# A change to a kernel

A Trainium2 kernel in raw Bass. Each change is traced through the code before it is run; then its result is given, and at the end why.

## The inputs

From the reference program:

~~~python
D_MODEL = 1024
BATCH = 1
SEQ = 256
DEPTH = 1
DEC_BATCH = 8
DEC_SEQ = 4
PAST_LEN = 2048
PAGE_SIZE = 128
D_MIX = D_MODEL
GLA_WIDTH = D_MIX // 2
GLA_HEADS = 4
GLA_DV = GLA_WIDTH // GLA_HEADS
GLA_KDIM = GLA_WIDTH // 2
GLA_DK = GLA_KDIM // GLA_HEADS
GLA_LOWRANK = 16
GLA_NORMALIZER = 16.0
HGRN_WIDTH = D_MIX - GLA_WIDTH
HGRN_EXPAND = 128
HGRN_HEADS = HGRN_WIDTH // HGRN_EXPAND
HGRN_DK = HGRN_EXPAND
HGRN_FDIM = HGRN_HEADS * HGRN_DK
HGRN_DV = HGRN_WIDTH // HGRN_HEADS
D_IN = 2 * GLA_KDIM + 2 * GLA_WIDTH + GLA_LOWRANK + 2 * HGRN_FDIM + 2 * HGRN_WIDTH
CHUNK = 64
N_EXPERTS = 32
TOP_K = 4
D_FF = D_MODEL
SWIGLU_LIMIT = 7.0
SWIGLU_ALPHA = 1.702
MOE_BLOCK = 128
PLE_DIM = 256
EPS = 1e-6
kernel_name = 'hymba_gla_hgrn2_moe_ple_step'
_drawn_inputs = setup_inputs
def setup_inputs(seed: int = 0) -> dict:
    key = jax.random.key(seed)
    ks = jax.random.split(key, 25)
    f32 = jnp.float32
    def nrm(k, shape, scale):
        return jax.random.normal(k, shape, f32) * scale
    return {
        'x_prompt': nrm(ks[0], (BATCH, SEQ, D_MODEL), 1.0),
        'x_sample': nrm(ks[1], (DEC_BATCH, DEC_SEQ, D_MODEL), 1.0),
        'p_prompt': nrm(ks[2], (DEPTH, BATCH, SEQ, PLE_DIM), 1.0),
        'p_sample': nrm(ks[3], (DEPTH, DEC_BATCH, DEC_SEQ, PLE_DIM), 1.0),
        'state_gla': nrm(ks[4], (DEPTH, DEC_BATCH, GLA_HEADS, GLA_DK, GLA_DV), 0.5),
        'state_hgrn': nrm(ks[5], (DEPTH, DEC_BATCH, HGRN_HEADS, HGRN_DK, HGRN_DV), 0.5),
        'g_mix': 1.0 + nrm(ks[6], (DEPTH, D_MODEL), 0.1),
        'w_in': nrm(ks[7], (DEPTH, D_MODEL, D_IN), D_MODEL ** -0.5),
        'w_gk2': nrm(ks[8], (DEPTH, GLA_LOWRANK, GLA_KDIM), GLA_LOWRANK ** -0.5),
        'b_gk2': nrm(ks[9], (DEPTH, GLA_KDIM), 0.1),
        'gn_gla': 1.0 + nrm(ks[10], (DEPTH, GLA_DV), 0.1),
        'lb_logits': nrm(ks[11], (DEPTH + 1, HGRN_FDIM), 0.1),
        'gn_hgrn': 1.0 + nrm(ks[12], (DEPTH, HGRN_DV), 0.1),
        'w_out': nrm(ks[13], (DEPTH, D_MIX, D_MODEL), D_MIX ** -0.5),
        'g_ffn': 1.0 + nrm(ks[14], (DEPTH, D_MODEL), 0.1),
        'w_router': nrm(ks[15], (DEPTH, D_MODEL, N_EXPERTS), D_MODEL ** -0.5),
        'b_router': nrm(ks[16], (DEPTH, N_EXPERTS), 0.01),
        'w_gu': nrm(ks[17], (DEPTH, N_EXPERTS, D_MODEL, 2 * D_FF), D_MODEL ** -0.5),
        'b_gu': nrm(ks[18], (DEPTH, N_EXPERTS, 2 * D_FF), 0.02),
        'w_dn': nrm(ks[19], (DEPTH, N_EXPERTS, D_FF, D_MODEL), D_FF ** -0.5),
        'b_dn': nrm(ks[20], (DEPTH, N_EXPERTS, D_MODEL), 0.02),
        'g_ple': 1.0 + nrm(ks[21], (DEPTH, D_MODEL), 0.1),
        'w_ple_gate': nrm(ks[22], (DEPTH, D_MODEL, D_MODEL), D_MODEL ** -0.5),
        'w_ple_proj': nrm(ks[23], (DEPTH, PLE_DIM, D_MODEL), PLE_DIM ** -0.5),
        'g_final': 1.0 + nrm(ks[24], (D_MODEL,), 0.1),
    }
def setup_inputs(seed=0):
    import zlib
    import numpy as np
    out = dict(_drawn_inputs(seed))
    spreads = {}
    factors = {'b_gu': 6.013, 'b_dn': 6.925, 'g_ple': 3.56}
    for name, (base, spread) in spreads.items():
        noise = np.random.default_rng([zlib.crc32(name.encode()), seed]).standard_normal(out[name].shape)
        drawn = base * np.exp(spread * noise) if base else spread * noise
        out[name] = __import__('jax').numpy.asarray(drawn.astype(out[name].dtype))
    for name, factor in factors.items():
        out[name] = (out[name] * factor).astype(out[name].dtype)
    return out
~~~

## The kernel

This version passes the check below. Parts that the changes do not touch are left out, as marked.

~~~python
from contextlib import ExitStack
import concourse.bass as bass
from concourse import mybir
F32 = mybir.dt.float32
I32 = mybir.dt.int32
U32 = mybir.dt.uint32
ALU = mybir.AluOpType
ACT = mybir.ActivationFunctionType
AX_X = mybir.AxisListType.X
P = 128
BANK = 512
EPS = 1e-6
# ... lines 13 to 20 left out
    def add(self, ins):
        self.n += 1
        ins.then_inc(self.sem, 1)
    def wait(self):
        self.eng.wait_ge(self.sem, self.base + self.n)
def build(nc, io, out):
    D = io["x_prompt"].shape[2]
    L = io["x_prompt"].shape[1]
    SB, SL = io["x_sample"].shape[:2]
    S = SB * SL
    T = L + S
    E = io["w_router"].shape[2]
    FF = io["w_dn"].shape[2]
# ... lines 34 to 37 left out
    KD = D // P
    KF = FF // P
    TT = L // P
    NT = TT + 1
# ... lines 42 to 44 left out
    KU = PAIRS + HH
# ... lines 46 to 64 left out
    GU_UNITS, DN_UNITS = KD // 2, 2
    UNITS = GU_UNITS + DN_UNITS
    ROWS_GU, ROWS_DN = D // P // GU_UNITS, FF // P // DN_UNITS
    UCOLS = ROWS_GU * 2 * FF
    UHALF = UCOLS // 2
    assert UCOLS == ROWS_DN * D and ROWS_GU == 2 and ROWS_DN == 4 and UHALF == 2 * FF
    with ExitStack() as ctx:
# ... lines 72 to 122 left out
        hT = sb("hT", [P, KD, T])
# ... lines 124 to 146 left out
        squares = tok[:].rearrange("p t d -> p (t d)")[:, 0:KD * T].rearrange("p (c t) -> p c t", t=T)
# ... lines 148 to 156 left out
        ones = sb("ones", [P, P])
# ... lines 158 to 199 left out
        memb = sb("memb", [P, NT, E])
        rankp = sb("rankp", [P, NT, E])
        cnt_f = sb("cnt_f", [1, E + 1])
# ... lines 203 to 205 left out
        ps = ctx.enter_context(nc.psum_tensor("ps", [P, 8, BANK], F32))
# ... lines 207 to 225 left out
        sq_ready = sem("sq_ready")
# ... lines 227 to 239 left out
        chain = sem("chain")
# ... lines 241 to 263 left out
        state_loaded = [sem(f"state_loaded{u}") for u in range(KU)]
# ... lines 265 to 281 left out
        pp_copied = sem("pp_copied")
# ... lines 283 to 285 left out
        h3_ready = sem("h3_ready")
        fin_ready = sem("fin_ready")
        xn_done = sem("xn_done")
        xn_copied = sem("xn_copied")
# ... lines 290 to 294 left out
        rank_done = sem("rank_done")
# ... lines 296 to 315 left out
        rows_added = sem("rows_added")
# ... lines 317 to 345 left out
        SQ_LAST = SQ0 + KD + KD // 2
        SUM_BANK = (7, 0, 7)
        P_BANK = (0, 1, 5, 0, 1, 0, 1, 0)
        O_BANK = (2, 3, 2, 3, 2, 3, 2, 3)
        O_SUMS = (4, 0)
        XN_BANK = (2, 6, 4)
        RANK_BANK = 3
        CB_BANK = (6, 7, 4, 5)
        LAST_BANK = (0, 6, 2, 4)
        XG_BANK = (2, 3, 6, 7)
        PAIRS_E = E // 2
        BIAS_PAIR = PAIRS_E // 2
        HALF_Q = QUAD // 2
# ... lines 359 to 362 left out
        CB_ALL = (PAIRS_E - 1) * (KD // 2)
        U_ALL = E * UNITS
        def unit_src(e, c):
            if c < GU_UNITS:
                n = ROWS_GU * P
                return io["w_gu"][0, e, c * n:(c + 1) * n, :].rearrange("(p k) n -> p (k n)", k=ROWS_GU)
            c, n = c - GU_UNITS, ROWS_DN * P
            return io["w_dn"][0, e, c * n:(c + 1) * n, :].rearrange("(p k) n -> p (k n)", k=ROWS_DN)
        V_SLOT, H_ONCE, S_ONCE = range(UNITS, UNITS + 3)
        places = [ring[:, c * UCOLS:(c + 1) * UCOLS] for c in range(UNITS)] + [late_pair[:], blk[:, 0:UCOLS]]
        slots = [(v[:, 0:UHALF], v[:, UHALF:UCOLS]) for v in places]
        slots.append((s0[:].rearrange("p i b v -> p (i b v)"), acc[:].rearrange("p c t -> p (c t)")[:, 0:UHALF]))
        place_loaded = u_loaded[0:UNITS + 1] + [w_loaded[0], state_loaded[0]]
        earlier_loads = {V_SLOT: 1, H_ONCE: NG + 1, S_ONCE: 1}
        FIRST = (3, 4, 5, H_ONCE, 0, 1, 2, V_SLOT, S_ONCE)
# ... lines 378 to 384 stand in the diff
            ORDER += [(e - 1, c) for c in range(GU_UNITS, UNITS)]
        nth = {ec: u for u, ec in enumerate(ORDER)}
        def used(e, c):
            return nth[e, c] + 1
        slot_of, before, turn = [], [], []
        queue = [(i, None) for i in FIRST]
        for u in range(U_ALL):
            i, prev = queue.pop(0)
            turn.append(slot_of.count(i) + 1 + earlier_loads.get(i, 0))
            slot_of.append(i)
# ... lines 395 to 397 left out
        last_use = {i: u for u, i in enumerate(slot_of)}
        pg_slots = [slots[i][k] for i in sorted(range(UNITS), key=lambda i: last_use[i])[0:2] for k in range(2)]
        pg_last = [last_use[i] for i in sorted(range(UNITS), key=lambda i: last_use[i])[0:2] for k in range(2)]
        ple_turn = [NG + 2, NG + 1, NG + 1, NG + 1]
        def weights(e, c, k):
            return slots[slot_of[nth[e, c]]][k]
        def wait_weights(eng, e, c):
            u = nth[e, c]
            eng.wait_ge(place_loaded[slot_of[u]], 16 * turn[u])
            if slot_of[u] == S_ONCE:
                eng.wait_ge(state_loaded[1], 16 * 2)
# ... lines 409 to 411 left out
        def overflow_blocks(eng, most, body, after=None):
# ... lines 413 to 434 left out
        def _(sp):
# ... lines 436 to 447 left out
            def load_state(u):
                sp.dma_start(states[u], state_dram(io["state_gla"], io["state_hgrn"], u)).then_inc(state_loaded[u], 16)
# ... lines 450 to 478 left out
            def load_first(u):
                (e, c), i = ORDER[u], slot_of[u]
                if i == S_ONCE:
                    sp.dma_start(slots[i][0], unit_src(e, c)[:, 0:UHALF]).then_inc(state_loaded[0], 16)
                    sp.dma_start(slots[i][1], unit_src(e, c)[:, UHALF:UCOLS]).then_inc(state_loaded[1], 16)
                else:
                    sp.dma_start(places[i], unit_src(e, c)).then_inc(place_loaded[i], 16)
# ... lines 486 to 488 left out
            for i in LOADS:
# ... lines 490 to 500 left out
                if i == V_SLOT:
                    sp.wait_ge(h_done, KD)
                load_first(FIRST.index(i))
# ... lines 504 to 510 stand in the diff
                    .then_inc(w_loaded[c], 16)
            for c in range(KD // 2):
                sp.wait_ge(u_used, pg_last[c] + 1)
                load_ple(c)
            most = most_rows(sp)
            def load_block(n, e, j):
                sp.wait_ge(u_used, U_ALL)
# ... lines 518 to 520 left out
                for c in range(UNITS):
                    sp.dma_start(places[c], unit_src(e, c)).then_inc(u_loaded[c], 16)
# ... lines 523 to 527 left out
            def store_half(t, half):
                sp.wait_ge(out_copied[t], half + 1)
                sp.dma_start(out[0][0, t * P:(t + 1) * P, half * BANK:(half + 1) * BANK], tok[:, t, half * BANK:(half + 1) * BANK]) \
# ... lines 531 to 534 left out
            sp.wait_ge(out_copied[TT], 2)
            sp.dma_start(out[1].rearrange("b l d -> (b l) d"), tok[0:S, TT, :]).then_inc(out_stored, 16)
            sp.wait_ge(out_stored, 16 * 5)
        @block.gpsimd
        def _(pool):
            lk = Links(pool, pool_link)
            lk.add(pool.memset(ident[:], 0.0))
            lk.add(pool.memset(ones[:], 1.0))
# ... lines 543 to 545 left out
            pool.affine_select(out=upper[:], in_=ones[:], compare_op=ALU.is_gt, fill=0.0, base=0,
# ... lines 547 to 564 left out
            lk.add(pool.affine_select(out=maskf[0:32, P:P + 32], in_=ones[0:32, 0:32], compare_op=ALU.is_ge, fill=0.0,
# ... lines 566 to 593 left out
            for i in range(2):
                pool.tensor_tensor(vmask[:, i], v_smp[:, i].unsqueeze(1).to_broadcast([P, SB, P]),
                                   smask[:].unsqueeze(2).to_broadcast([P, SB, P]), ALU.mult).then_inc(vm_ready, 1)
            pool.wait_ge(ss_ready, 2)
            pool.memset(tok[32:64, TT, :], 0.0).then_inc(tok_zeroed, 1)
            pool.wait_ge(tok_zeroed, 1)
            pool.memset(tok[64:P, TT, :], 0.0).then_inc(tok_zeroed, 1)
        @block.scalar
        def _(act):
            lk = Links(act, act_link)
            act.dma_start(tok[:, 1, :], io["x_prompt"][0, P:2 * P, :]).then_inc(x_loaded, 16)
            act.dma_start(tok[0:S, TT, :], io["x_sample"].rearrange("b l d -> (b l) d")).then_inc(x_loaded, 16)
            load_vec_rows(act, VEC_PARTS[4:])
            for c in range(KD):
                act.wait_ge(xg0_ready, c + 1)
                act.copy(hT[:, c, :], ps[:, c, 0:T]).then_inc(xT_copied, 1)
                if c == 0:
                    act.wait_ge(gk2_zeroed, 2)
                    act.dma_start(r1w[:, :, 0:RANK], io["w_in"][0, :, c_r1:c_r1 + RANK].rearrange("(c p) n -> p c n", p=P)) \
                        .then_inc(r1w_loaded, 16)
# ... lines 614 to 620 stand in the diff
                lk.wait()
                act.activation(rinv[to], lnbuf[to], ACT.Exp, scale=-0.5).then_inc(rinv_ready, 1)
            act.wait_ge(xT_copied, KD)
            for c in (0, 4):
                act.activation(squares[:, c:c + 4, :], hT[:, c:c + 4, :], ACT.Square).then_inc(sq_ready, 1)
            act.dma_start(w_rt[:], io["w_router"][0].rearrange("(c p) n -> p c n", p=P)).then_inc(small_loaded, 16)
            act.dma_start(b_rt[:], io["b_router"][0:1, :].to_broadcast([P, E])).then_inc(small_loaded, 16)
            act.dma_start(p_tok[:, 0:TT, :], io["p_prompt"][0, 0].rearrange("(t p) d -> p t d", p=P)).then_inc(ple_loaded, 16)
            act.dma_start(p_tok[0:S, TT, :], io["p_sample"][0].rearrange("b l d -> (b l) d")).then_inc(ple_loaded, 16)
# ... lines 630 to 639 left out
            act.activation(gs[:, 2], gs[:, 2], ACT.Ln, bias=ones[:, 0:1], scale=1.0).then_inc(gs_exp, 1)
# ... lines 641 to 671 left out
            def heads_rinv(i):
                act.preload_act_table_set("natural_log_exp_and_others")
# ... lines 674 to 678 left out
            def copy_heads(*heads):
                for h in heads:
                    act.wait_ge(o_done, h + 1)
                    act.copy(o_raw[:, h, :], ps[:, O_BANK[h], 0:T]).then_inc(o_copied, 1)
                    act.activation(osq[:, h, :], ps[:, O_BANK[h], 0:T], ACT.Square).then_inc(osq_ready, 1)
# ... lines 684 to 692 left out
            for c in range(KD):
                act.wait_ge(h_ready, c + 1)
                act.activation(squares[:, c, :], hT[:, c, :], ACT.Square).then_inc(sq_ready, 1)
            inv_rms(1)
            act.wait_ge(rc_done, 1)
            act.copy(rcol[:, 0:TT], ps[:, 0, 0:TT * P:P]).then_inc(rc_copied, 1)
            act.copy(rcol[0:S, TT:NT], ps[0:S, 0, TT * P:TT * P + 1]).then_inc(rc_copied, 1)
            act.wait_ge(rc_copied, 2)
            for t, (t0, n) in enumerate(tiles):
                act.wait_ge(xn_done, t + 1)
                act.activation(tok[0:n, t, :].rearrange("n (j k p) -> n j k p", k=ROWS_GU, p=P),
                               ps[0:n, XN_BANK[t]:XN_BANK[t] + 2, :].rearrange("p b n -> p (b n)")
                               .rearrange("n (j p k) -> n j k p", k=ROWS_GU, p=P), ACT.Copy,
                               scale=rcol[0:n, t:t + 1]).then_inc(xn_copied, 1)
# ... lines 707 to 709 left out
            def copy_gathered(g, j):
                act.wait_ge(xg_done, gathered(g, j))
                n = HALF_Q if g == 0 else QUAD
                bank = XG_BANK[j] if g == 0 else 2
# ... lines 714 to 719 left out
            def copy_rows(e):
                act.wait_ge(u_used, used(e, UNITS - 1))
                to = y2[e // 2 % 2][(e % 2) * SLOTS:(e % 2 + 1) * SLOTS]
                for half in range(2 if e < E - 1 else 1):
                    act.copy(to[:, half * BANK:(half + 1) * BANK], ps[half * SLOTS:(half + 1) * SLOTS, 5, :]).then_inc(yr_copied, 1)
# ... lines 725 to 731 stand in the diff
                act.wait_ge(gate_ready, e + 1)
                act.activation(sbuf, gbuf, ACT.Sigmoid, scale=SWIGLU_ALPHA).then_inc(sigm_ready, 1)
                if e == 0:
# ... lines 735 to 770 left out
            def closing():
                for c in range(KD // 2):
                    act.wait_ge(rows_added, CB_ALL + c + 1)
                    act.activation(squares[:, 2 * c:2 * c + 2, :], hT[:, 2 * c:2 * c + 2, :], ACT.Square).then_inc(sq_ready, 1)
                inv_rms(2)
                act.preload_act_table_set("sigmoid_and_others")
# ... lines 777 to 784 stand in the diff
                lk.add(act.activation(rcol[0:S, TT:NT], ps[0:S, 1, TT:NT], ACT.Ln, bias=eps[0:S, 0:1], scale=1.0 / D))
                lk.wait()
                act.activation(rcol[:, 0:TT], rcol[:, 0:TT], ACT.Exp, scale=-0.5).then_inc(rinv_ready, 1)
                act.activation(rcol[0:S, TT:NT], rcol[0:S, TT:NT], ACT.Exp, scale=-0.5).then_inc(rinv_ready, 1)
                act.wait_ge(rinv_ready, 5)
                act.wait_ge(rc_done, 2)
                for half in range(2):
                    act.activation(tok[:, 0, half * BANK:(half + 1) * BANK], ps[:, 6 + half, :], ACT.Copy, scale=rcol[:, 0:1]) \
                        .then_inc(out_copied[0], 1)
                act.activation(tok[0:S, TT, 0:BANK], ps[0:S, 4, :], ACT.Copy, scale=rcol[0:S, TT:NT]).then_inc(out_copied[TT], 1)
# ... lines 795 to 804 left out
        def _(pe):
            def mm(o, lhsT, rhs, start, stop):
                return pe.matmul(o, lhsT, rhs, start=start, stop=stop, skip_group_check=True)
# ... lines 808 to 810 left out
            def keep_busy(bank, n):
                for i in range(n):
                    mm(ps[:, bank, BANK - P:BANK], ident[:], ident[:], True, True)
            keep_busy(KD - 1, 9)
# ... lines 815 to 820 left out
            keep_busy(KD - 1, 3)
            pe.wait_ge(x_loaded, 32)
            for c in range(KD):
# ... lines 824 to 827 left out
                turn_x(c, TT).then_inc(xT_done, 1)
# ... lines 829 to 831 left out
            def project_chunk(j, a, base=0):
                for c in range(KD):
                    if a is acc and j == 0:
                        pe.wait_ge(xg0_ready, c + 1)
                    ins = mm(ps[:, base + j, 0:T], wst[:, j, c, :], a[:, c, :], c == 0, c == KD - 1)
                ins.then_inc(z_done, 1)
            for j in range(G):
# ... lines 839 to 841 left out
                if j == 1:
                    pe.wait_ge(consts_ready, 2)
                    pe.wait_ge(sq_summed, 1)
                    mm(ps[:, SUM_BANK[0], 0:T], ones[:], squares[:, 0, :], True, True).then_inc(ss_ready, 1)
                if j == G - 2:
# ... lines 847 to 849 left out
                    for c in range(KD):
                        q = slice((c % 4) * 32, (c % 4 + 1) * 32)
                        ins = mm(ps[q, 7, 0:T], r1w[:, c, :], aT[:, c, :], c < 4, c >= 4)
                    ins.then_inc(r1_done, 1)
            pe.wait_ge(r1_copied, 1)
            for u in range(PAIRS):
                ins = mm(ps[:, 5 + u, 0:T], gk2[:, u * P:(u + 1) * P], r1T[:], True, True)
# ... lines 857 to 902 left out
            for h in range(HEADS):
# ... lines 904 to 911 left out
                mm(ps[r, b, L:T], e_k[:, u, L:T], q[:, L:T], True, True).then_inc(att_done, 1)
# ... lines 913 to 933 left out
            for i in range(2):
                for h in range(4 * i, 4 * i + 4):
                    pe.wait_ge(state_loaded[unit(h)], 16)
# ... lines 937 to 942 left out
            def head_out(h):
# ... lines 944 to 950 left out
                mm(ps[:, b, L:T], smp[:, h // 4, :], ident[:, (h % 4) * S:(h % 4 + 1) * S], False, True).then_inc(o_done, 1)
# ... lines 952 to 957 left out
            def head_sums(i):
                for h in range(4 * i, 4 * i + 4):
                    pe.wait_ge(osq_ready, h + 1)
                    pe.wait_ge(o_copied, h + 1)
                    mm(ps[:, O_SUMS[i] + h % 4, 0:T], ones[:], osq[:, h, :], True, True).then_inc(oss_ready, 1)
# ... lines 963 to 996 left out
            def halves(bank, lhsT, rhs0, rhs1, start, stop):
                mm(ps[0:SLOTS, bank, :], lhsT, rhs0, start, stop)
                return mm(ps[SLOTS:P, bank, :], lhsT, rhs1, start, stop)
            def stream_chunk(c):
                pe.wait_ge(sq_ready, SQ0 + c + 1)
                pe.wait_ge(xg_ready, c + 1)
                ins = mm(ps[E:2 * E, SUM_BANK[1], 0:T], ones[:, 0:E], squares[:, c, :], c == 0, c == KD - 1)
                if c == KD - 1:
                    ins.then_inc(ss_ready, 1)
                ins = mm(ps[0:E, 1, 0:T], w_rt[:, c, :], aT[:, c, :], c == 0, c == KD - 1)
# ... lines 1007 to 1014 left out
            def project_out(c, h0, h1):
                for h in range(h0, h1):
                    if c == 0:
                        pe.wait_ge(o_ready, h + 1)
                    ins = mm(ps[:, out_bank(c), 0:T], out_weights(c, h), acc[:, h, :], h == 0, h == HEADS - 1)
                return ins
            def rows_chunk(c, t):
                t0, n = tiles[t]
                return pe.transpose(ps[0:n, XN_BANK[t] + c // 4, (c % 4) * P:(c % 4 + 1) * P], aT[:, c, t0:t0 + n], ident[:])
# ... lines 1024 to 1030 left out
            for c in range(4, KD):
# ... lines 1032 to 1037 left out
                for k in chunks:
                    for t in range(TT):
                        rows_chunk(k, t)
            stream_chunk(KD - 1)
# ... lines 1042 to 1050 stand in the diff
            ins.then_inc(lg_done, 1)
            pe.wait_ge(rinv_ready, 2)
# ... lines 1053 to 1058 stand in the diff
                    for half in range(2):
                        mm(ps[half * SLOTS:(half + 1) * SLOTS, b, :], ehot[r], bgu[r, half * BANK:(half + 1) * BANK],
                           True, False)
            def bias(e):
# ... lines 1063 to 1071 left out
            pe.wait_ge(xn_copied, 1)
            keep_busy(XN_BANK[0], 3)
            pe.wait_ge(memb_ready, 1)
            for t, (t0, n) in enumerate(tiles):
# ... lines 1076 to 1082 stand in the diff
            keep_busy(XN_BANK[0], 6)
            pe.wait_ge(xn_copied, NT)
            pe.wait_ge(tok_zeroed, 2)
            pe.wait_ge(rows_zeroed, 1)
            def gather_chunk(g, c):
                j = c // 2
                if c % 2 == 0:
                    if g:
                        pe.wait_ge(xs_copied, gathered(g, j) - 1)
                    if j == 0 and g:
                        pe.wait_ge(sel_ready, sel_made(g))
                    if j == 1 and g == 0:
                        pe.wait_ge(cnt_ready, 1)
                bank = XG_BANK[j] if g == 0 else 2
                n = HALF_Q if g == 0 else QUAD
                w = n * SLOTS
                for t in range(NT):
                    if g == 0 and c == 0:
                        pe.wait_ge(sel_ready, t + 1)
                    ins = mm(ps[:, bank, (c % 2) * w:(c % 2 + 1) * w], tok[:, t, c * P:(c + 1) * P],
# ... lines 1103 to 1105 left out
            def gather_second(i):
# ... lines 1107 to 1109 left out
                for c in range(4):
                    for t in range(NT):
                        ins = mm(ps[:, 2, c * w:(c + 1) * w], tok[:, t, (4 * i + c) * P:(4 * i + c + 1) * P],
                                 sel[:, t, HALF_Q:QUAD].rearrange("p x s -> p (x s)"), t == 0, t == NT - 1)
                ins.then_inc(xg_done, 1)
            def combine(p, c, bank):
                ins = mm(ps[:, bank, 0:T], y2[p % 2][:, c * P:(c + 1) * P], selT[:], True, p != BIAS_PAIR)
                if p == BIAS_PAIR:
                    if c == 2:
                        pe.wait_ge(gateT_copied, 1)
                    ins = mm(ps[:, bank, 0:T], b_dn[:, c * P:(c + 1) * P], gateT, False, True)
                return ins
            def combine_half(p, half):
# ... lines 1123 to 1134 stand in the diff
            def gate_up(e, c):
                if c % ROWS_GU == 0:
                    wait_weights(pe, e, c // ROWS_GU)
# ... lines 1138 to 1147 left out
            def hid_cols(k):
                return ubuf.rearrange("p (f k) -> p k f", k=ROWS_DN)[:, k, :]
            def down(e):
                pe.wait_ge(hT_copied, e + 1)
# ... lines 1152 to 1167 stand in the diff
                        for k in range(PLE // P):
                            ins = mm(ps[:, 4, 0:T], w_pp[:, k, i * P:(i + 1) * P], pT[:, k, :], k == 0, k == PLE // P - 1)
                        ins.then_inc(pp_done, 1)
            for c in range(3):
                gather_chunk(0, c)
            for e in range(E):
# ... lines 1174 to 1193 left out
                for k in range(ROWS_DN):
# ... lines 1195 to 1198 left out
                elif g + 1 < E // QUAD:
                    ahead, later = (2 * j,), (2 * j + 1,)
                else:
# ... lines 1202 to 1209 stand in the diff
                    pe.wait_ge(selg_ready, g + 1)
                    pe.wait_ge(hT_copied, e + 1)
                    for t, (t0, m) in enumerate(tiles):
# ... lines 1213 to 1219 left out
            def extra_block(n, e, j):
                pe.wait_ge(pp_copied, KD)
                pe.wait_ge(yr_copied, 2 * E - 1)
                pe.wait_ge(last_copied, 1)
                pe.wait_ge(st_copied, PAIRS_E)
                pe.wait_ge(rows_added, CB_ALL)
# ... lines 1226 to 1235 left out
                for c in range(KD):
# ... lines 1237 to 1240 left out
                    for b in range(2):
                        w0 = c * UHALF + b * FF
# ... lines 1243 to 1245 left out
                for k in range(ROWS_DN):
# ... lines 1247 to 1253 left out
                for c in range(DN_UNITS):
                    j = GU_UNITS + c
                    pe.wait_ge(u_loaded[j], n * 16 + 16 * (turn[last_use[j]] + 1))
                    for k in range(ROWS_DN):
                        x0 = k * P + c * SLOTS
                        w0 = j * UCOLS + k * D
                        ins = halves(5, hidT[:, x0:x0 + SLOTS], ring[:, w0:w0 + BANK], ring[:, w0 + BANK:w0 + D],
                                     c == 0 and k == 0, c == DN_UNITS - 1 and k == ROWS_DN - 1)
# ... lines 1262 to 1264 left out
                for c in range(KD):
# ... lines 1266 to 1269 left out
                    mm(ps[:, 6, 0:T], yrow[r, x0:x0 + P], selT1[r, :], True, True).then_inc(ov_cb_done, 1)
                pe.wait_ge(ov_added, n * KD + KD)
            def closing(reloads):
                pe.wait_ge(pp_copied, KD)
                pe.wait_ge(yr_copied, 2 * E - 1)
                pe.wait_ge(st_copied, PAIRS_E)
                pe.wait_ge(rows_added, CB_ALL)
                for c in range(KD):
                    if c == KD // 2:
                        pe.wait_ge(last_copied, 1)
                    ins = combine(PAIRS_E - 1, c, LAST_BANK[c // 2] + c % 2)
# ... lines 1281 to 1294 left out
                for c in range(KD):
# ... lines 1296 to 1304 left out
                    if c == 1:
                        pe.wait_ge(sq_summed, 2)
                        mm(ps[:, SUM_BANK[2], 0:T], ones[:], squares[:, 0, :], True, True).then_inc(ss_ready, 1)
# ... lines 1308 to 1315 left out
                pe.wait_ge(sq_ready, SQ_LAST + KD - 1)
                final_sums(KD - 2, False, False)
                pe.wait_ge(sq_ready, SQ_LAST + KD)
# ... lines 1319 to 1326 left out
        def _(dve):
# ... lines 1328 to 1331 left out
            for c in range(KD):
                dve.wait_ge(xT_done, c + 1)
                dve.tensor_scalar(acc[:, c, :], ps[:, c, 0:T], vecT[:, V_MIX + c:V_MIX + c + 1], None, ALU.mult).then_inc(xg0_ready, 1)
            dve.wait_ge(sq_ready, 2)
# ... lines 1336 to 1338 left out
            dve.tensor_tensor(squares[:, 0, :], squares[:, 0, :], squares[:, 1, :], ALU.add).then_inc(sq_summed, 1)
# ... lines 1340 to 1346 left out
            for c in range(KD):
                dve.tensor_tensor(aT[:, c, :], acc[:, c, :], rinv[:], ALU.mult).then_inc(norm_ready, 1)
            for j in range(G):
                dve.wait_ge(z_done, j + 1)
                dve.tensor_tensor(z[:, j, :], ps[:, j, 0:T], rinv[:], ALU.mult).then_inc(z_copied, 1)
# ... lines 1352 to 1355 left out
            dve.scalar_tensor_tensor(gs[:, 1], gs[:, 0], -1.0, gs[:, 0], ALU.mult, ALU.max).then_inc(gs_bias, 1)
# ... lines 1357 to 1377 left out
            dve.tensor_scalar(f2, lam[:, PAIRS:KU, :], -1.0, 1.0, ALU.mult, ALU.add).then_inc(forget_ready, 1)
# ... lines 1379 to 1414 left out
            for t, (t0, n) in enumerate(tiles):
# ... lines 1416 to 1424 left out
                if t == 0:
# ... lines 1426 to 1428 left out
                    dve.tensor_tensor(i2, i2, acc[:, 0:G, :], ALU.mult).then_inc(v_ready, 1)
# ... lines 1430 to 1472 left out
            def head_norm(h):
# ... lines 1474 to 1477 left out
                dve.tensor_tensor(acc[:, h, :], o_raw[:, h, :], z[:, Z_G1 + h, :], ALU.mult).then_inc(o_ready, 1)
# ... lines 1479 to 1487 left out
            for half in range(2):
                dve.wait_ge(su_done, 2 + half)
                for j in range(HH):
                    st = states[PAIRS + j][:, half * 4:half * 4 + 4, :]
                    dve.tensor_tensor(st, st, ps[:, 4 + j, :].rearrange("p (s v) -> p s v", v=P), ALU.add).then_inc(su_used, 1)
                if half == 0:
                    dve.wait_ge(sig_ready, 4)
                    g1 = z[:, Z_G1:Z_G1 + GH, :]
                    lk.add(dve.tensor_tensor(g1, g1, acc[:, 0:GH, :], ALU.mult))
# ... lines 1497 to 1509 left out
            for c in range(KD):
                dve.wait_ge(h_done, c + 1)
                dve.tensor_tensor(hT[:, c, :], hT[:, c, :], ps[:, 4 + (c if c < 4 else c % 2), 0:T], ALU.add).then_inc(h_ready, 1)
                dve.wait_ge(h_ready, c + 1)
                dve.tensor_scalar(aT[:, c, :], hT[:, c, :], vecT[:, V_FFN + c:V_FFN + c + 1], None, ALU.mult).then_inc(xg_ready, 1)
# ... lines 1515 to 1519 left out
            for t, (t0, n) in enumerate(tiles):
                ins = dve.scalar_tensor_tensor(logit[0:n, t, :], ps[0:n, 1, t * E:(t + 1) * E], rcol[0:n, t:t + 1], b_rt[0:n, :],
                                               ALU.mult, ALU.add)
# ... lines 1523 to 1541 left out
            dve.tensor_tensor(memb[:], gated[:, :, 0, :], gated[:, :, 1, :], ALU.add).then_inc(memb_ready, 1)
# ... lines 1543 to 1547 left out
            lk.add(dve.tensor_tensor(pk[:], pk[:], psum_k[:, :, 1:2].to_broadcast([P, NT, TOPK]), ALU.mult))
            dve.wait_ge(rank_done, 1)
            for t, (t0, n) in enumerate(tiles):
                lk.add(dve.scalar_tensor_tensor(rankp[0:n, t, :], ps[0:n, RANK_BANK, t * E:(t + 1) * E], 1.0, memb[0:n, t, :],
                                                ALU.add, ALU.mult))
            lk.wait()
            for t in range(NT):
# ... lines 1555 to 1560 stand in the diff
            lk.wait()
            dve.tensor_copy(cnt_i[:], cnt_f[:]).then_inc(cnt_ready, 1)
            lk.add(dve.tensor_tensor(gated.rearrange("p t k e -> p (t k) e"), onehot.rearrange("p t k e -> p (t k) e"),
                                     pk[:].rearrange("p t k -> p (t k)").unsqueeze(2).to_broadcast([P, NT * TOPK, E]), ALU.mult))
# ... lines 1565 to 1573 left out
            def add_half(p, half):
                k = 4 * p + 2 * half
                if k:
                    dve.wait_ge(rows_added, k)
                dve.wait_ge(cb_done, k + 1)
                a = hT[:, 4 * half + 2:4 * half + 4, :]
                dve.tensor_tensor(a, a, ps[:, CB_BANK[2]:CB_BANK[2] + 2, 0:T], ALU.add).then_inc(rows_added, 1)
                dve.wait_ge(cb_done, k + 2)
                a = hT[:, 4 * half:4 * half + 2, :]
                dve.tensor_tensor(a, a, ps[:, CB_BANK[0]:CB_BANK[0] + 2, 0:T], ALU.add).then_inc(rows_added, 1)
            for e in range(E):
                if e % QUAD == 0:
# ... lines 1586 to 1590 left out
                    dve.tensor_tensor(selg[:], sel[:], gate_e[:, :, e:e + QUAD].unsqueeze(3).to_broadcast([P, NT, QUAD, SLOTS]),
                                      ALU.mult).then_inc(selg_ready, 1)
# ... lines 1593 to 1597 left out
                dve.wait_ge(u_used, used(e, GU_UNITS - 1))
# ... lines 1599 to 1601 left out
                dve.wait_ge(gate_ready, e + 1)
                dve.scalar_tensor_tensor(ubuf, ubuf, 1.0, gbuf, ALU.add, ALU.mult).then_inc(up_ready, 1)
                dve.wait_ge(up_ready, 2 * e + 2)
                dve.wait_ge(sigm_ready, e + 1)
# ... lines 1606 to 1613 stand in the diff
            def extra_block(n, e, j):
                dve.wait_ge(selg_ready, E // QUAD)
                dve.wait_ge(hid_ready, E)
                dve.wait_ge(rows_added, CB_ALL)
                dve.wait_ge(st_done, PAIRS_E)
# ... lines 1619 to 1623 left out
                for a, b, m in ((0, TT, P), (TT, NT, S)):
                    ins = dve.tensor_tensor(selg[0:m, a:b, 0:2, :], sel[0:m, a:b, 0, :].unsqueeze(2).to_broadcast([m, b - a, 2, SLOTS]),
                                            gate_e[0:m, a:b, bass.ds(e, 1)].unsqueeze(2).to_broadcast([m, b - a, 2, SLOTS]),
                                            ALU.mult)
# ... lines 1628 to 1632 left out
                dve.scalar_tensor_tensor(ubuf, ubuf, 1.0, gbuf, ALU.add, ALU.mult).then_inc(ov_chain, 1)
                dve.wait_ge(ov_chain, n * 4 + 3)
                dve.wait_ge(ov_sig, n + 1)
                dve.tensor_tensor(ubuf, ubuf, sbuf, ALU.mult).then_inc(ov_hid, 1)
                for c in range(KD):
                    dve.wait_ge(ov_cb_done, n * KD + (c + 1))
                    dve.tensor_tensor(hT[:, c, :], hT[:, c, :], ps[:, 6, 0:T], ALU.add).then_inc(ov_added, 1)
# ... lines 1640 to 1643 left out
            def closing():
                for m in range(KD // 2):
                    dve.wait_ge(cb_done, CB_ALL + m + 1)
                    a = hT[:, 2 * m:2 * m + 2, :]
                    b = LAST_BANK[m]
                    dve.tensor_tensor(a, a, ps[:, b:b + 2, 0:T], ALU.add).then_inc(rows_added, 1)
                    dve.wait_ge(rows_added, CB_ALL + m + 1)
                    for k in (2 * m, 2 * m + 1):
                        dve.tensor_scalar(aT[:, k, :], hT[:, k, :], vecT[:, V_PLE + k:V_PLE + k + 1], None, ALU.mult) \
                            .then_inc(xg_ready, 1)
                n_sq = SQ0 + KD
                for a, b in ((0, 2), (4, 6)):
                    dve.wait_ge(sq_ready, n_sq + b // 2 + 1)
                    lk.add(dve.tensor_tensor(squares[:, a:a + 2, :], squares[:, a:a + 2, :], squares[:, b:b + 2, :], ALU.add))
                lk.wait()
                lk.add(dve.tensor_tensor(squares[:, 0:2, :], squares[:, 0:2, :], squares[:, 4:6, :], ALU.add))
                lk.wait()
                dve.tensor_tensor(squares[:, 0, :], squares[:, 0, :], squares[:, 1, :], ALU.add).then_inc(sq_summed, 1)
                def finish(c):
                    dve.wait_ge(pg_sig, c + 1)
                    lk.add(dve.tensor_tensor(pgt[:, c % 2], pgt[:, c % 2], acc[:, c, :], ALU.mult))
# ... lines 1665 to 1670 stand in the diff
                    dve.wait_ge(sq_ready, SQ_LAST + c + 1)
                    if c > 1:
                        dve.wait_ge(sq_summed, c + 1)
                    dve.tensor_tensor(squares[:, 0, :], squares[:, 0, :], squares[:, c, :], ALU.add).then_inc(sq_summed, 1)
                dve.wait_ge(rinv_ready, 3)
                for c in range(KD):
                    dve.wait_ge(pg_done, c + 1)
                    dve.tensor_tensor(pgt[:, c % 2], ps[:, P_BANK[c], 0:T], rinv[:], ALU.mult).then_inc(pg_scaled, 1)
# ... lines 1679 to 1683 left out
                for half in range(2):
                    dve.tensor_scalar(tok[:, 1, half * BANK:(half + 1) * BANK], ps[:, 2 + half, :], rcol[:, 1:2], None, ALU.mult) \
                        .then_inc(out_copied[1], 1)
                dve.tensor_scalar(tok[0:S, TT, BANK:D], ps[0:S, 5, :], rcol[0:S, TT:NT], None, ALU.mult).then_inc(out_copied[TT], 1)
# ... lines 1688 to 1714 left out
~~~

## The check

Each version is built for the chip and then run in the instruction-level simulator with its race detector on. The run must end, and the outputs must be finite and agree with the reference within bounds. A version can fail by a data race, a semaphore race, a deadlock, NaN or inf, wrong values, a read of memory that it has not written, or a refusal by the build. The simulator fills memory that was never written with NaN and refuses most reads of bytes that still belong to an earlier tile. The race detector takes semaphore waits and drains, with what follows from them, as order. Queue order serves between TensorE's matmuls and transposes, except in the row-tile case below; on another engine it does not order a compute instruction's write after an earlier compute instruction's read, whatever the distance. It also counts as data races, when nothing orders them, two engines on one PSUM bank and 32-partition quadrant, reads included; two matmuls from different row tiles of one tiling mode into one bank and quadrant; and two Pool instructions in which different Q7 cores both read or both write the same 16 partitions, the cores being counted from each operand's start partition. A wait on an engine's compute instruction covers its earlier compute instructions. Most reads of SBUF or PSUM bytes last written under another tensor's name are refused, padding included.

## Change 1, to the kernel above

~~~diff
--- before.py
+++ after.py
@@ -378,7 +378,8 @@
         LOADS = (3, 4, 5, 0, 1, 2, H_ONCE, V_SLOT, S_ONCE)
         assert FIRST.index(H_ONCE) < GU_UNITS and FIRST.index(S_ONCE) <= 2 * GU_UNITS
         w_out_late = [late_pair[:, a:a + UHALF].rearrange("p (c n) -> p c n", c=KD) for a in (UHALF, 0)]
-        PP0 = E - KD
+        PP0 = E - KD - 2
+        LAST_SLOT = E - 2
         ORDER = [(0, c) for c in range(GU_UNITS)]
         for e in range(1, E + 1):
             ORDER += [(e, c) for c in range(GU_UNITS) if e < E]
@@ -504,7 +505,11 @@
             for u in range(len(FIRST), U_ALL):
                 e, c = ORDER[u]
                 sp.wait_ge(u_used, before[u] + 1)
-                sp.dma_start(places[slot_of[u]], unit_src(e, c)).then_inc(place_loaded[slot_of[u]], 16)
+                if u == U_ALL - 1:
+                    sp.dma_start(slots[slot_of[u]][0], unit_src(e, c)[:, 0:UHALF]).then_inc(place_loaded[slot_of[u]], 16)
+                    sp.dma_start(slots[slot_of[u]][1], unit_src(e, c)[:, UHALF:UCOLS]).then_inc(state_loaded[2], 16)
+                else:
+                    sp.dma_start(places[slot_of[u]], unit_src(e, c)).then_inc(place_loaded[slot_of[u]], 16)
             def load_ple(c):
                 sp.dma_start(pg_slots[c].rearrange("p (c n) -> p c n", c=2),
                              io["w_ple_gate"][0, 2 * c * P:(2 * c + 2) * P, :].rearrange("(c p) n -> p c n", p=P)) \
@@ -614,7 +619,8 @@
             for j in range(4):
                 act.dma_start(gk2[j * 32:j * 32 + RANK, :], io["w_gk2"][0]).then_inc(r1w_loaded, 16)
             def inv_rms(k):
-                act.preload_act_table_set("natural_log_exp_and_others")
+                if k != 1:
+                    act.preload_act_table_set("natural_log_exp_and_others")
                 act.wait_ge(ss_ready, k + 1)
                 to, src = (slice(0, E), slice(E, 2 * E)) if k == 1 else (slice(0, P), slice(0, P))
                 lk.add(act.activation(lnbuf[to], ps[src, SUM_BANK[k], 0:T], ACT.Ln, bias=eps[src, 0:1], scale=1.0 / D))
@@ -725,7 +731,7 @@
             for j in range(QUAD):
                 copy_gathered(0, j)
             def copy_pp(e):
-                if e >= PP0:
+                if PP0 <= e < PP0 + KD:
                     act.wait_ge(pp_done, e - PP0 + 1)
                     act.copy(acc[:, e - PP0, :], ps[:, 4, 0:T]).then_inc(pp_copied, 1)
             for e in range(E):
@@ -777,8 +783,9 @@
                 for c in range(KD):
                     act.wait_ge(pg_scaled, c + 1)
                     act.activation(pgt[:, c % 2], pgt[:, c % 2], ACT.Sigmoid).then_inc(pg_sig, 1)
-                    act.wait_ge(h3_ready, c + 1)
-                    act.activation(squares[:, c, :], hT[:, c, :], ACT.Square).then_inc(sq_ready, 1)
+                    if c < KD - 1:
+                        act.wait_ge(h3_ready, c + 1)
+                        act.activation(squares[:, c, :], hT[:, c, :], ACT.Square).then_inc(sq_ready, 1)
                 act.preload_act_table_set("natural_log_exp_and_others")
                 act.wait_ge(ss_ready, 4)
                 lk.add(act.activation(rcol[:, 0:TT], ps[:, 1, 0:TT], ACT.Ln, bias=eps[:, 0:1], scale=1.0 / D))
@@ -1042,9 +1049,8 @@
             for t in range(TT):
                 rows_chunk(KD - 1, t).then_inc(xn_done, 1)
             pe.wait_ge(h_ready, KD)
-            for c in range(KD):
-                ins = rows_chunk(c, TT)
-            ins.then_inc(xn_done, 1)
+            for c in range(KD // 2):
+                rows_chunk(c, TT)
             pe.wait_ge(lgs_ready, 1)
             for t, (t0, n) in enumerate(tiles):
                 ins = pe.transpose(ps[0:n, 1, t * E:(t + 1) * E], lgs[:, t0:t0 + n], ident[0:E, 0:E])
@@ -1053,6 +1059,9 @@
             for t, (t0, n) in enumerate(tiles):
                 ins = pe.transpose(ps[0:n, 0, t * P:t * P + E], rinv[0:E, t0:t0 + n], ident[0:E, 0:E])
             ins.then_inc(rc_done, 1)
+            for c in range(KD // 2, KD):
+                ins = rows_chunk(c, TT)
+            ins.then_inc(xn_done, 1)
             def add_bias():
                 for b in range(2):
                     r = slice(b * SLOTS, (b + 1) * SLOTS)
@@ -1076,7 +1085,8 @@
                 for s in range(t + 1):
                     m = tiles[s][1]
                     lhs = upper[0:m, 0:n] if s == t else ones[0:m, 0:n]
-                    mm(ps[0:n, RANK_BANK, t * E:(t + 1) * E], lhs, memb[0:m, s, :], s == 0, s == t)
+                    ins = mm(ps[0:n, RANK_BANK, t * E:(t + 1) * E], lhs, memb[0:m, s, :], s == 0, s == t)
+            ins.then_inc(rank_done, 1)
             for s, (_, m) in enumerate(tiles):
                 ins = mm(ps[0:1, RANK_BANK, NT * E:(NT + 1) * E], ones[0:m, 0:1], memb[0:m, s, :], s == 0, s == NT - 1)
             ins.then_inc(rank_done, 1)
@@ -1123,12 +1133,15 @@
                 pe.wait_ge(yr_copied, 4 * p + 4)
                 pe.wait_ge(st_copied, p + 1)
                 if 2 * p + half + 2 > PP0:
-                    pe.wait_ge(pp_copied, 2 * p + half + 2 - PP0)
-                if 4 * p + 2 * half:
-                    pe.wait_ge(rows_added, 4 * p + 2 * half)
-                if half:
+                    pe.wait_ge(pp_copied, min(2 * p + half + 2 - PP0, KD))
+                k = 4 * p + 2 * half
+                if k:
+                    pe.wait_ge(rows_added, k - 1)
+                if half and p < PAIRS_E - 2:
                     pe.wait_ge(yr_copied, 4 * p + 6)
                 for i in (2, 3, 0, 1):
+                    if i == 0 and k:
+                        pe.wait_ge(rows_added, k)
                     ins = combine(p, 4 * half + i, CB_BANK[i])
                     if i % 2:
                         ins.then_inc(cb_done, 1)
@@ -1152,16 +1165,18 @@
                 if e:
                     pe.wait_ge(yr_copied, 2 * e)
                 if e >= 2:
-                    pe.wait_ge(rows_added, 2 * (e - 2) + 1)
+                    pe.wait_ge(rows_added, 2 * (e - 2) + (1 if e < LAST_SLOT else 3))
                 for c in range(DN_UNITS):
                     wait_weights(pe, e, GU_UNITS + c)
                     for k in range(ROWS_DN):
+                        if k == ROWS_DN // 2 and nth[e, GU_UNITS + c] == U_ALL - 1:
+                            pe.wait_ge(state_loaded[2], 16 * 2)
                         x0 = k * P + c * SLOTS
                         w, w0 = weights(e, GU_UNITS + c, k // 2), (k % 2) * D
                         ins = halves(5, hidT[:, x0:x0 + SLOTS], w[:, w0:w0 + BANK], w[:, w0 + BANK:w0 + D],
                                      c == 0 and k == 0, c == DN_UNITS - 1 and k == ROWS_DN - 1)
                     ins.then_inc(u_used, 1)
-                    if c == 0 and e >= PP0:
+                    if c == 0 and PP0 <= e < PP0 + KD:
                         i = e - PP0
                         if i == 0:
                             pe.wait_ge(u_used, last_use[S_ONCE] + 1)
@@ -1202,8 +1217,10 @@
                     ahead, later = (), ()
                 for c in ahead:
                     gather_chunk(g + 1, c)
-                if e >= 2:
+                if 2 <= e <= LAST_SLOT:
                     combine_half(e // 2 - 1, e % 2)
+                if e == LAST_SLOT:
+                    combine_half(e // 2 - 1, 1)
                 for c in later:
                     gather_chunk(g + 1, c)
                 if e % 2 == 1:
@@ -1555,6 +1572,7 @@
                 dve.tensor_tensor(sel[:, t, 0:HALF_Q], iota1[:, 0:SLOTS].unsqueeze(1).to_broadcast([P, HALF_Q, SLOTS]),
                                   rankp[:, t, 0:HALF_Q].unsqueeze(2).to_broadcast([P, HALF_Q, SLOTS]),
                                   ALU.is_equal).then_inc(sel_ready, 1)
+            dve.wait_ge(rank_done, 2)
             lk.add(dve.tensor_copy(cnt_f[:, 0:E], ps[0:1, RANK_BANK, NT * E:(NT + 1) * E]))
             lk.wait()
             lk.add(dve.tensor_reduce(cnt_f[:, E:E + 1], cnt_f[:, 0:E], AX_X, ALU.max))
@@ -1606,8 +1624,10 @@
                 dve.tensor_tensor(ubuf, ubuf, sbuf, ALU.mult).then_inc(hid_ready, 1)
                 if e + 1 < E:
                     hot(e + 1)
-                if e >= 2:
+                if 2 <= e <= LAST_SLOT:
                     add_half(e // 2 - 1, e % 2)
+                if e == LAST_SLOT:
+                    add_half(e // 2 - 1, 1)
             dve.wait_ge(u_used, U_ALL)
             dve.tensor_copy(y2[(PAIRS_E - 1) % 2][SLOTS:P, BANK:D], ps[SLOTS:P, 5, :]).then_inc(last_copied, 1)
             most = most_rows(dve)
@@ -1665,6 +1685,8 @@
                     lk.wait()
                     dve.tensor_tensor(hT[:, c, :], hT[:, c, :], pgt[:, c % 2], ALU.add).then_inc(h3_ready, 1)
                     dve.wait_ge(h3_ready, c + 1)
+                    if c == KD - 1:
+                        dve.tensor_tensor(squares[:, c, :], hT[:, c, :], hT[:, c, :], ALU.mult).then_inc(sq_ready, 1)
                     dve.tensor_scalar(fin[:, c, :], hT[:, c, :], vecT[:, V_FIN + c:V_FIN + c + 1], None, ALU.mult) \
                         .then_inc(fin_ready, 1)
                 def add_square(c):
~~~

### Trace

1. The hunks, in order.
 - `PP0` 24 → 22; new `LAST_SLOT` = 30 (E = 32, KD = 8).
 - SP: the last weight unit is loaded as two halves, the second on `state_loaded[2]`.
 - `inv_rms(1)` loses its table preload.
 - `copy_pp` is limited to 22 <= e < 30.
 - ACT squares chunks 0..6 in `closing`; DVE squares chunk 7.
 - PE: the sample transposes of `rows_chunk(c, TT)` are split around the logit and `rc_done` transposes.
 - PE: a first `rank_done` increment moves ahead of the count matmuls, making two.
 - `combine_half`: waits on `pp_copied`, `rows_added`, `yr_copied` change.
 - `down`: the `rows_added` wait changes; a `state_loaded[2]` wait is added; the pp range is limited.
 - PE and DVE loops: both halves of pair 14 run at e = 30.
 - DVE waits `rank_done` 2 before the counts.

2. Split last load. `load_state` raises `state_loaded[u]` once, by 16, and the new half load gives 32. `down` waits `place_loaded` at its turn for the first half and, at k = 2 of unit U_ALL-1, `pe.wait_ge(state_loaded[2], 16 * 2)`. `weights(..., k // 2)` takes half 1 exactly from k = 2. Both loads follow `sp.wait_ge(u_used, before[u] + 1)`. The printed lines agree.

3. Preload removed for k = 1. The function that builds the preload is only a table hint in the printed code; the Trainium skill states that the compiler's back end places a load before each activation that needs one. No value depends on it here.

4. Chunk 7 squared on DVE. Could its `sq_ready` increment overtake ACT's seventh? `finish(7)` first waits `pg_sig` 8, which ACT raises on the Sigmoid issued after Square 6. A wait on an engine's compute instruction covers its earlier compute instructions, so the increments are ordered. The operand `hT[:, 7]` is waited for by `h3_ready, c + 1`, in the line above the new multiply. Both inputs and the output are SBUF, which suits VectorE.

5. Sample transposes. t = TT = 2 uses `XN_BANK[2]` = 4, banks 4 and 5: chunks 0..3 in bank 4, then 4..7 in bank 5 after `rc_done`. `xn_done` still rises last, so ACT's t = 2 copy sees all eight. `h_ready` KD is waited for before the first part.

6. Rank. PE now does, for bank `RANK_BANK` = 3: rank matmuls to `ps[0:n, 3, 0:96]`, then `ins.then_inc(rank_done, 1)`, then at once the three matmuls `mm(ps[0:1, RANK_BANK, NT * E:(NT + 1) * E], ...)`, then the second increment. DVE does `dve.wait_ge(rank_done, 1)` and reads `ps[0:n, RANK_BANK, t * E:(t + 1) * E]` for t = 0, 1, 2, partitions from 0.
 The columns are disjoint: 0..95 read, 96..127 written. The quadrant is not: the write is partition 0, the reads have n = 128, 128 and 32 from partition 0, so all meet quadrant 0 of bank 3.
 Does anything order the two engines? Value 1 comes from the rank matmul of t = 2, before the count matmuls. Between that increment and the count matmuls PE has no wait, so nothing makes PE wait for the DVE reads. On DVE, `dve.wait_ge(rank_done, 2)` stands only after the reads and after `sel`, ahead of `cnt_f`. Thus the count matmuls are ordered neither before nor after the rankp reads. The Trainium skill's PSUM page says that a TensorE write and a VectorE read on one bank and quadrant collide whatever the columns. The check counts it as a data race. In the earlier code one increment, after the counts, kept the reads behind all of PE's writes there.

7. `combine_half`. At k = 4p + 2half, banks 4 and 5 need the previous half's first add, `rows_added` k - 1; banks 6 and 7 need k, waited for at i = 0. `add_half` adds banks 4, 5 first, then 6, 7, so the split matches. For (14, 1): `yr_copied` 4p + 4 = 60 means row copies through e = 29, the last `down` before it; the dropped wait for 62 would have needed `down(30)`, which comes later. `pp_copied`: at (14, 0) 8, at (14, 1) min(9, 8) = 8. Both are reachable.

8. pp in bank 4: e = 22..29, i = 0..7. `down(e)` has waited `rows_added` 2(e - 2) + 1, so bank 4 of that slot's combine was read. The writes to `acc` wait for the S_ONCE unit's last use. This part is covered.

9. `down`'s new wait, `2 * (e - 2) + (1 if e < LAST_SLOT else 3)`. e = 2: 1, from the first add of half (0, 0). e = 29: 55. e = 30: 56 + 3 = 59, the first add of (14, 1), issued in that slot. e = 31: 58 + 3 = 61.
 Who raises it to 61? DVE's loop calls `add_half` once for e = 2..29 and twice for e = 30: 30 calls, two increments each, 60 = CB_ALL. The next increment is in DVE's `closing`, after `cb_done` CB_ALL + 1, which comes from PE's closing combine of pair 15. That combine follows `pe.wait_ge(yr_copied, 2 * E - 1)`, which needs `down(31)`. DVE itself stands at `dve.wait_ge(u_used, U_ALL)`, which also needs `down(31)`. So PE waits at 61 for ever. The earlier code asked 59 there. The printed increments give a second certain failure, a hang.

10. Which is met first? The rank reads come once, before the gathers and before expert 0. The stop at 61 needs 31 experts to have run. The race does not depend on timing, as no semaphore connects the pair, and the detector is on during the run. The hang would be reported only when nothing more can proceed.

11. Forecast: failure. The unordered count matmuls in bank 3 against DVE's rankp reads should be reported first as a data race; the unsatisfiable wait for 61 in `down(31)` stands behind it and is the main alternative, if the stop is what gets reported.

Verdict before the run: it fails with a data race (chance of passing: 2 in 100).

### Result

The version failed with a data race.

~~~text
PsumBankConflict: PSUM bank conflict (core 0): DVE READ(ps) and the earlier PE WRITE(ps) both use PSUM bank 3, partitions 0-31, and nothing orders them: the earlier instruction is PE instruction #591 and engine DVE is only synchronized with PE instructions through #589.
Prior Instruction I-2202 :  PE Matmult out=[dt.float32@ps_set+1632:[[4096, 1], [1, 32]]] in=[dt.float32@memb_set+32:[[96, 128], [1, 32]], dt.float32@ones_set:[[128, 128], [1, 1]]] start_tensor_calc=False stop_tensor_calc=False tile_size=(128, 32) tile_position=(0, 0) 
Current Instruction I-5896 : DVE TensorScalarPtr wait:S[rank_done]>=1 out=[dt.float32@rankp_set:[[96, 128], [1, 32]]] in=[dt.float32@ps_set+1536:[[4096, 128], [1, 32]], 1, dt.float32@memb_set:[[96, 128], [1, 32]]] op0=AluOpType.add reverse0=False op1=AluOpType.mult reverse1=False apply_transpose=False is_tensor_scalar_addr=False is_scalar_tensor_tensor=True is_tensor_tensor_scan=False negate_second_output=False  update:S[chain]++1
~~~

## Trying a fix

Step 6 found this: the `PE Matmult` at `ps_set+1632` (counts) meets the DVE read at `ps_set+1536`, which waits only `rank_done` >= 1. The counts need a wait behind all rankp reads: `sel_ready` 1 gives it. Step 9's unsatisfiable 61 in `down(31)` must become 59.

~~~diff
--- before.py
+++ after.py
@@ -1088,4 +1088,5 @@
                     ins = mm(ps[0:n, RANK_BANK, t * E:(t + 1) * E], lhs, memb[0:m, s, :], s == 0, s == t)
             ins.then_inc(rank_done, 1)
+            pe.wait_ge(sel_ready, 1)
             for s, (_, m) in enumerate(tiles):
                 ins = mm(ps[0:1, RANK_BANK, NT * E:(NT + 1) * E], ones[0:m, 0:1], memb[0:m, s, :], s == 0, s == NT - 1)
@@ -1166,5 +1167,5 @@
                     pe.wait_ge(yr_copied, 2 * e)
                 if e >= 2:
-                    pe.wait_ge(rows_added, 2 * (e - 2) + (1 if e < LAST_SLOT else 3))
+                    pe.wait_ge(rows_added, 2 * (e - 2) + (3 if e == LAST_SLOT else 1))
                 for c in range(DN_UNITS):
                     wait_weights(pe, e, GU_UNITS + c)
~~~

The first `sel` follows `lk.wait()` after all three rankp reads, so PE's wait puts the counts behind them. DVE needs only `rank_done` 1 to reach that `sel`, and asks for 2 afterwards, so no cycle arises. `down(30)` and `down(31)` both wait for 59, the bank 4 and 5 add of (14, 1), and DVE reaches 60 at e = 30. The remaining risk is a fault in left-out lines around the split load or the moved pair. Chance of passing: 85 in 100.

The patched version passed the check.

The run confirms that the patched version passes; it was not run on a chip. The wait on `sel_ready` cures the race; it also holds the counts behind the first `sel`, which the race does not need. An increment on the last `rankp` read would order less. "Must become 59" is too strong: 60 is also reached. No run tested the `down` hunk alone.

## Why change 1 failed

The deciding rule is in the check and the Trainium skill's PSUM page: two engines must not use one bank and quadrant together without order, whatever the columns. Before the change, the only `rank_done` increment followed the counts.

That page reports `PSUM_COLLISION` and wrong read data on trn2, so on a chip the `rankp` read can come back wrong where the two overlap in time.

The trace in hindsight. The forecast was right, and step 6 decided it. Step 10's ranking is settled by the message.

Step 9 recounts correctly from the printed increments, but no run reached that hang: the failing version stopped at the race, and the patched version asks 59 at e = 30 and 31.

Step 7's order of `down(30)` after the combine rests on left-out lines of the expert loop.

To carry over. When a semaphore increment is moved earlier to release a reader sooner, list the writes that it used to cover and check that each one that hits the PSUM bank and quadrant being read, even at other columns, is still ordered against the read in some other way.
